# A change to a kernel

A Trainium2 kernel in raw Bass. Each change is traced through the code before it is run; then its result is given, and at the end why.

## The inputs

From the reference program:

~~~python
D_MODEL = 1024
BATCH = 1
SEQ = 2048
DEPTH = 1
GRID_W = 64
CTX_LEN = 256
N_HEADS = 8
N_KV_HEADS = 2
HEAD_DIM = 64
WINDOW = 128
BLOCK = 128
ROPE_BASE = 10000.0
M_HEADS = 4
M_DIM = 128
CHUNK = 128
CONV_W = 3
ATT_WIDTH = N_HEADS * HEAD_DIM
KV_WIDTH = N_KV_HEADS * HEAD_DIM
M_WIDTH = M_HEADS * M_DIM
MIX_WIDTH = ATT_WIDTH + M_WIDTH
IN_SPLITS = (ATT_WIDTH, KV_WIDTH, KV_WIDTH, M_WIDTH, M_WIDTH, M_WIDTH, M_WIDTH, 4 * M_HEADS)
IN_COLS = sum(IN_SPLITS)
N_EXPERTS = 16
EXPERT_FF = 512
CAPACITY = 2
EPS = 1e-6
NEG = -1e30
f32 = jnp.float32
D_MIX = D_MODEL
ATTN_HEADS = 4
QK_NOPE_DIM = 128
QK_ROPE_DIM = 64
QK_HEAD_DIM = QK_NOPE_DIM + QK_ROPE_DIM
V_HEAD_DIM = 128
ATTN_WIDTH = ATTN_HEADS * V_HEAD_DIM
Q_LORA_RANK = 256
KV_LORA_RANK = 128
ROPE_THETA = 10000.0
Q_BLOCK = 128
LRU_WIDTH = D_MIX - ATTN_WIDTH
LRU_HEADS = 4
LRU_BLOCK = LRU_WIDTH // LRU_HEADS
CONV_WIDTH = 4
LRU_C = 8.0
IN_PROJ_WIDTH = Q_LORA_RANK + KV_LORA_RANK + QK_ROPE_DIM + 2 * LRU_WIDTH
def setup_inputs(seed=0):
    out = dict(first_inputs(seed))
    for name, value in second_inputs(seed + 1).items():
        if name != "x":
            out[name + "_2"] = value
    return out
def setup_inputs(seed=0):
    import zlib
    import numpy as np
    out = dict(_drawn_inputs(seed))
    spreads = {}
    factors = {'norm1_w': 5.118,
     'norm2_w': 6.051,
     'q_norm_w': 8.0,
     'k_norm_w': 8.0,
     'sink': 8.0,
     'mlstm_norm_w': 5.51,
     'norm1_g_2': 3.895,
     'q_a_norm_2': 8.0,
     'kv_a_norm_2': 11.626,
     'q_norm_2': 8.0,
     'k_norm_2': 8.0,
     'lru_ba_2': 64.0,
     'lru_bx_2': 48.728,
     'attn_out_norm_2': 31.2,
     'lru_out_norm_2': 28.024,
     'b_router_group_2': 38.792,
     'b_router_expert_2': 45.272,
     'conv_b_2': 8.0,
     'norm2_g_2': 8.0}
    for name, (base, spread) in spreads.items():
        noise = np.random.default_rng([zlib.crc32(name.encode()), seed]).standard_normal(out[name].shape)
        drawn = base * np.exp(spread * noise) if base else spread * noise
        out[name] = __import__('jax').numpy.asarray(drawn.astype(out[name].dtype))
    for name, factor in factors.items():
        out[name] = (out[name] * factor).astype(out[name].dtype)
    return out
~~~

## The kernel

This version passes the check below. Parts that the changes do not touch are left out, as marked.

~~~python
from contextlib import ExitStack
import concourse.bass as bass
import numpy as np
from concourse import mybir
F32 = mybir.dt.float32
BF16 = mybir.dt.bfloat16
I32 = mybir.dt.int32
U32 = mybir.dt.uint32
ALU = mybir.AluOpType
ACT = mybir.ActivationFunctionType
AX = mybir.AxisListType.X
P = 128
D = 1024
# ... lines 14 to 94 left out
class SecondModulation:
    UNITS = Modulation.TURNS * KD
    RING, LENT = 10, 3
    def __init__(self, nc, stack, w_ada):
# ... lines 99 to 101 left out
        self.landed = [nc.alloc_semaphore(f"mod2_landed{j}") for j in range(self.RING)]
# ... lines 103 to 176 left out
class FirstWeights:
    def __init__(self, nc, stack, w_in, x_rows):
# ... lines 179 to 181 left out
        self.x_landed = [nc.alloc_semaphore(f"inp1_x_landed{j}") for j in range(2)]
        self.fm_landed, self.tm_landed = nc.alloc_semaphore("inp1_fm_landed"), nc.alloc_semaphore("inp1_tm_landed")
    def load(self, sp):
        for j in range(2):
            sp.dma_start(self.x[:, j, :], self.x_rows[j * P:(j + 1) * P, :]).then_inc(self.x_landed[j], 16)
# ... lines 187 to 334 left out
def first_projection(nc, K, groups, first_weights, late_mod, rope, q_norm, k_norm, taps, tm_out, qT_out, kT_out, conv_out, tm_k,
                     gate_rows):
    TB, G, D2 = 2, 256, M_DIM
    w, x, x_landed = first_weights.w, first_weights.x, first_weights.x_landed
# ... lines 339 to 362 left out
    with Stage(nc, "inp1") as s:
# ... lines 364 to 388 left out
        names = ("dch", "rooted", "x_scaled", "turned", "hT_ready", "unit", "fm_kept", "tm_kept",
                 "w_ready", "squared", "summed", "q_rooted", "qch", "rotated", "q_turned", "q_kept", "q_stored",
                 "zeroed", "edged", "cch", "conved", "silued", "scaled", "y_stored", "k_turned", "k_kept", "k_stored", "gated", "passed")
        (dch, rooted, x_scaled, turned, hT_ready, unit, fm_kept, tm_kept,
         w_ready, squared, summed, q_rooted, qch, rotated, q_turned, q_kept, q_stored,
# ... lines 394 to 419 left out
        def _(sp):
            def load(g, par, i, xs, A, B):
                for j in range(TB):
                    if late(g):
                        sp.wait_ge(turned, g * TB * 2 - TB * 2 + 2 * (j + 1))
                    sp.dma_start(x[:, j, :], xs[bass.ds(i * G + j * P, P), :]).then_inc(x_landed[j], 16)
# ... lines 426 to 447 left out
        def _(dve):
            def norm(g, par, i, xs, A, B):
                ch = Chain(dve, dch, g, 2 * TB)
                for j in range(TB):
                    dve.wait_ge(x_landed[j], g * 16 + 16)
# ... lines 453 to 459 left out
            def rotate(b, par):
                dve.wait_ge(tm_kept, b * NT + NT)
                for j in range(TB):
                    dve.tensor_tensor(qsq[:, j, :], tm[:, j, 0:W], tm[:, j, 0:W], ALU.mult).then_inc(squared, 1)
                    dve.wait_ge(squared, b * TB + (j + 1))
                    dve.tensor_reduce(qst[:, j, 0, :], qsq[:, j, :].rearrange("p (h d) -> p h d", d=HEAD), AX, ALU.add
                                      ).then_inc(summed, 1)
# ... lines 467 to 495 left out
            def rotate_keys(b, par):
# ... lines 497 to 501 left out
                for j in range(TB):
                    dve.tensor_reduce(qst[:, j, 0, HEADS:H], qsq[:, j, c].rearrange("p (h d) -> p h d", d=HEAD), AX, ALU.add
                                      ).then_inc(summed, 1)
# ... lines 505 to 588 left out
        def _(act):
# ... lines 590 to 602 left out
            def q_root(b):
                for j in range(TB):
                    act.wait_ge(summed, b * TB + (j + 1))
# ... lines 606 to 618 left out
            def q_root_ctx(b):
                act.wait_ge(summed, b * TB + TB)
# ... lines 621 to 827 left out
class OutWeights:
    def __init__(self, nc, stack, name, w_out, halves, first_place):
        self.nc, self.stack, self.name, self.view = nc, stack, name, w_out.rearrange("(k p) n -> p k n", p=P)
        self.half, self.ahead = [first_place], halves
        self.landed = [nc.alloc_semaphore(f"{name}_landed{h}") for h in range(2)]
# ... lines 833 to 846 left out
class OutRows:
    def __init__(self, nc, stack, name, layer, n_logits, rows_in, h_back, mo_rows, turned_in, x_in, norm_w, w_router, gate_row,
# ... lines 849 to 863 left out
        self.mix_landed, self.direct_landed, self.x_landed = (
            [nc.alloc_semaphore(f"{name}_{part}_landed{j}") for j in range(2)] for part in ("mix", "direct", "x"))
# ... lines 866 to 875 left out
    def load_x(self, sp, t, j):
        sp.dma_start(self.x[:, j, :], self.x_in[bass.ds(t * P, P), :]).then_inc(self.x_landed[j], 16)
# ... lines 878 to 911 left out
class ChunkRows:
    def __init__(self, nc, stack, tm_k, tm1):
# ... lines 914 to 917 left out
        self.landed = nc.alloc_semaphore("ml_kv_landed")
# ... lines 919 to 923 left out
def window_attention(nc, K, tm1, qT, kT, sink, att_out, chunk_rows, gate_rows, b_gates, steps, leaving):
# ... lines 925 to 930 left out
    with Stage(nc, "att") as s:
# ... lines 932 to 957 left out
        names = ("scored", "bounded", "exped", "turned", "keptA", "keptD", "r_kept", "mixed", "shifted", "sink_exped",
                 "summed", "r_ready", "done", "passed")
        (scored, bounded, exped, turned, keptA, keptD, r_kept, mixed, shifted, sink_exped,
         summed, r_ready, done, passed) = (s.sem(n) for n in names)
# ... lines 962 to 1104 left out
        def _(dve):
# ... lines 1106 to 1124 left out
            def body(n, j):
# ... lines 1126 to 1136 left out
                dve.tensor_tensor(sums[:, j, :], sums[:, j, :], es[:, j, :], ALU.add).then_inc(summed, 1)
                dve.wait_ge(summed, n * 2 + 1)
                dve.reciprocal(sums[:, j, :], sums[:, j, :]).then_inc(summed, 1)
                dve.wait_ge(summed, n * 2 + 2)
# ... lines 1141 to 1190 left out
class StepGates:
    PARTS = 3
    def __init__(self, nc, stack):
# ... lines 1194 to 1197 left out
        self.landed = nc.alloc_semaphore("ml_rows_landed")
class GateColumns:
    NC, H = ROWS // P, M_HEADS
    W = NC * H
    def __init__(self, nc, s, K, g, b_gates, banks, steps):
# ... lines 1203 to 1225 left out
        names = ("landed", "built", "dch", "shrunk", "exped", "logged", "forgot", "summed", "r_ready", "rowed", "scanned",
                 "backed", "kept", "turned", "topped", "argued", "all_exped", "mx_ready", "mx_rowed", "neg_ready", "placed", "parted")
        (self.landed, self.built, self.dch, self.shrunk, self.exped, self.logged, self.forgot, self.summed, self.r_ready,
# ... lines 1229 to 1269 left out
    def products(self, pe):
# ... lines 1271 to 1273 left out
        forgot, summed, built, r_ready, rowed, scanned = (self.forgot, self.summed, self.built, self.r_ready, self.rowed,
# ... lines 1275 to 1283 left out
        mm.then_inc(summed, 1)
# ... lines 1285 to 1318 left out
    def chain(self, dve):
# ... lines 1320 to 1323 left out
        dch, landed, shrunk, logged, forgot, summed = self.dch, self.landed, self.shrunk, self.logged, self.forgot, self.summed
# ... lines 1325 to 1339 left out
        dve.wait_ge(summed, 1)
# ... lines 1341 to 1701 left out
def out_projection(nc, name, K, layer, rows, make_rows, out_weights, scale2, shift2, n_logits, x_out, xn_out, logits_out, direct_rows,
# ... lines 1703 to 1713 left out
    with Stage(nc, name) as s:
# ... lines 1715 to 1718 left out
        xo = s.sb("xo", [P, 2, D])
# ... lines 1720 to 1738 left out
        mix_landed, direct_landed, x_landed = rows.mix_landed, rows.direct_landed, rows.x_landed
        x_stored = [s.sem(f"x_stored{j}") for j in range(2)]
        names = ("dch", "inverted", "msq", "rooted", "gated", "mix_ready", "turned", "mixT_ready", "made", "taken", "xsq",
                 "xrooted", "xn_ready", "xturned", "h2T_ready", "folding", "routed_across", "lgT_ready", "routed", "lg_ready",
                 "direct_scaled", "normed_scaled", "right_dve", "right_pool", "left_made", "parted", "summed", "x_added")
        (dch, inverted, msq, rooted, gated, mix_ready, turned, mixT_ready, made, taken, xsq,
         xrooted, xn_ready, xturned, h2T_ready, folding, routed_across, lgT_ready, routed, lg_ready,
         direct_scaled, normed_scaled, right_dve, right_pool, left_made, parted, summed, x_added) = (s.sem(n) for n in names)
# ... lines 1747 to 1758 left out
        def nth(t):
            return 16 * (t // 2 + 1)
# ... lines 1761 to 1763 left out
        def _(sp):
            def load_direct(t):
                q = t // 2
                if t >= 2:
                    sp.wait_ge(direct_landed[t % 2], nth(t - 2))
# ... lines 1769 to 1775 left out
            def load_x(t):
                if t < 4:
                    sp.wait_ge(taken, 2 * (t - 1))
                else:
                    sp.wait_ge(x_added, t - 3)
                rows.load_x(sp, t, t % 2)
            if early_choice:
                early_choice.load(sp)
            if not given:
                direct_rows.all_stored(sp)
                rows.load_direct(sp, 0, 0, 0)
                mix_rows.all_stored(sp)
                rows.load_mix(sp, 0, 0)
                rows.load_direct(sp, 1, 1, 1)
                sp.dma_start(nw[:, :], rows.norm_w.to_broadcast([P, 512])).then_inc(nw_landed, 16)
                rows.load_mix(sp, 1, 1)
            out_weights.load_rest(sp)
            if not given:
                rows.load_x(sp, 0, 0)
                sp.dma_start(wr[:, :, :], rows.w_router).then_inc(wr_landed, 16)
            if given:
                mix_rows.all_stored(sp)
            load_mix(2)
            load_direct(2)
            load_direct(3)
            load_mix(3)
            if not given:
                sp.wait_ge(direct_scaled, 2)
                sp.wait_ge(normed_scaled, 2)
                rows.load_x(sp, 1, 1)
            load_x(2)
            load_x(3)
            load_mix(4)
            load_mix(5)
            for q in range(1, PAIRS - 1):
                load_direct(2 * q + 2)
                load_direct(2 * q + 3)
                load_mix(2 * q + 4)
                load_x(2 * q + 2)
                load_mix(2 * q + 5)
                load_x(2 * q + 3)
            if ring:
                for n in range(ring.RING - ring.LENT):
                    ring.load(sp, n)
                sp.wait_ge(made, made_by(PAIRS - 1))
                for n in range(ring.RING - ring.LENT, ring.RING):
                    ring.load(sp, n)
        @block.vector
        def _(dve):
            NF = 5 if layer == 1 else 3
            def square_mix(t):
                j = t % 2
                ch = Chain(dve, dch, t, NF)
                hv = mix[:, j, :]
                dve.wait_ge(mix_landed[j], MIX_LOADS * (t // 2 + 1))
                if layer == 1:
                    ch.done(dve.tensor_tensor(hv, hv, h2[:, j, 0, :], ALU.add))
                ch.done(dve.tensor_tensor(sq[:, 0:512], hv, hv, ALU.mult))
                dve.tensor_reduce(st[:, j, 0, 0:NG], sq[:, 0:512].rearrange("p (g d) -> p g d", g=NG), AX, ALU.add
                                  ).then_inc(msq, 1)
            def scale_mix(t):
                j = t % 2
                ch = Chain(dve, dch, t, NF, NF - 3 if layer == 1 else NF - 2)
                hv = mix[:, j, :]
                hg = hv.rearrange("p (g d) -> p g d", g=NG)
                dve.wait_ge(rooted, t + 1)
                ch.done(dve.reciprocal(st[:, j, 2, 0:NG], st[:, j, 1, 0:NG]))
                if layer == 1:
                    dve.wait_ge(gated, t + 1)
                if t == 0:
                    dve.wait_ge(nw_landed, 16)
                ch.done(dve.tensor_tensor(hg, hg, st[:, j, 2, 0:NG].unsqueeze(2).to_broadcast([P, NG, GW]), ALU.mult))
                ins = dve.tensor_tensor(hv, hv, nw[:, :], ALU.mult)
                if layer == 1:
                    ch.done(ins)
                    ins = dve.tensor_tensor(hv, hv, h2[:, j, 1, :], ALU.mult)
                ins.then_inc(mix_ready, 1)
            def room(t):
                if t >= 2:
                    dve.wait_ge(x_stored[t % 2], 32 * (t // 2))
            def finish(t):
                j = t % 2
# ... lines 1858 to 1863 stand in the diff
                                         ).then_inc(xsq, 1)
                dve.wait_ge(xrooted, t + 1)
                dve.reciprocal(su[:, j, 2:3], su[:, j, 1:2]).then_inc(inverted, 1)
                dve.wait_ge(inverted, t + 1)
                if t >= 2:
                    dve.wait_ge(xturned, 2 * t - 2)
                dve.tensor_scalar(xn[:, j, :], xo[:, j, :], su[:, j, 2:3], None, ALU.mult).then_inc(xn_ready, 1)
            def first_rest(t):
                dve.wait_ge(made, t + 1)
                dve.wait_ge(x_landed[t], 16)
                for h in range(2):
                    dve.tensor_tensor(xo[:, t, cols[h]], psO[:, t, h, :], x[:, t, cols[h]], ALU.add).then_inc(taken, 1)
                finish(t)
            def join(q, i, to, other, done, n):
                dve.wait_ge(made, made_by(q, i))
                dve.wait_ge(parted, n)
                return dve.tensor_tensor(to, bank(q, i), other, ALU.add).then_inc(done, 1)
            dve.wait_ge(gr_landed, 16)
            dve.wait_ge(direct_weights_landed, 32)
            for h in range(2):
                dve.tensor_tensor(w_direct[:, :, cols[h]], w_direct[:, :, cols[h]], gr[:, cols[h]].unsqueeze(1).to_broadcast([P, KH, BANK]),
                                  ALU.mult).then_inc(direct_scaled, 1)
            for t in range(2):
                square_mix(t)
                scale_mix(t)
            dve.wait_ge(direct_scaled, 2)
            dve.tensor_tensor(t1, w_direct[:, :, cols[1]], w_direct[:, :, cols[0]], ALU.subtract).then_inc(right_dve, 1)
            square_mix(2)
            scale_mix(2)
            dve.wait_ge(normed_scaled, 2)
            dve.wait_ge(right_dve, 1)
            dve.tensor_tensor(t2, w_normed[:, :, cols[1]], t1, ALU.subtract).then_inc(right_dve, 1)
            square_mix(3)
            scale_mix(3)
            for t in range(2):
                first_rest(t)
            for q in range(1, PAIRS):
                a, b, c, d = (2 * q + n for n in range(4))
                more = q + 1 < PAIRS
                n = 4 * (q - 1)
                dve.wait_ge(made, made_by(q, P1))
                if q > 1:
                    dve.wait_ge(summed, 4 * q - 4)
                dve.tensor_copy(part[:, 0, :], bank(q, P1)).then_inc(parted, 1)
                room(a)
                join(q, P2, xo[:, 0, cols[0]], part[:, 0, :], summed, n + 1)
                if more:
                    square_mix(c)
                elif picks:
                    dve.wait_ge(lg_ready, EARLY_ROWS)
                    early_choice.add_bias(dve)
                join(q, P6, part[:, 1, :], part[:, 0, :], parted, n + 1)
                if more:
                    scale_mix(c)
                join(q, P7, part[:, 2, :], part[:, 1, :], parted, n + 2)
                if more:
                    square_mix(d)
                elif picks:
                    early_choice.choose_group(dve)
                join(q, P5, part[:, 3, :], part[:, 1, :], parted, n + 2)
                room(b)
                join(q, P5, xo[:, 1, cols[1]], part[:, 2, :], summed, n + 3)
                if more:
                    scale_mix(d)
                join(q, P3, xo[:, 0, cols[1]], part[:, 3, :], summed, n + 4)
                finish(a)
                join(q, P4, xo[:, 1, cols[0]], part[:, 2, :], summed, n + 4)
                finish(b)
            if picks:
                early_choice.choose_experts(dve)
        @block.scalar
        def _(act):
            def gate(t):
                if layer == 1:
                    j = t % 2
                    act.wait_ge(mix_landed[j], MIX_LOADS * (t // 2 + 1))
                    act.activation(h2[:, j, 1, :], h2[:, j, 1, :], ACT.Sigmoid).then_inc(gated, 1)
            def root_mix(t):
                j = t % 2
                act.wait_ge(msq, t + 1)
# ... lines 1944 to 2016 left out
        def _(pe):
# ... lines 2018 to 2030 left out
            def multiply(q, i, lhs, rhs):
# ... lines 2032 to 2036 left out
                elif i in (P2, P6, P7):
                    pe.wait_ge(summed, n - 3 + i)
                elif i == P3:
                    pe.wait_ge(summed, n + 1)
                else:
                    pe.wait_ge(parted, n + 1 if i == P5 else n + 2)
                for k in range(KH):
                    mm = pe.matmul(bank(q, i), lhs[:, k, :], rhs[:, k, :], start=(k == 0), stop=(k == KH - 1))
                mm.then_inc(made, 1)
            def turn(t):
                pe.wait_ge(mix_ready, t + 1)
                if t:
                    pe.wait_ge(mixT_ready, t)
                for k in range(4):
                    mm = pe.transpose(psM[:, k * P:(k + 1) * P], mix[:, t % 2, k * P:(k + 1) * P], K["ident"][:, :])
                mm.then_inc(turned, 1)
            def turn_xn(t):
                pe.wait_ge(xn_ready, t + 1)
                for q in range(2):
                    if t:
                        pe.wait_ge(h2T_ready, 2 * t + q - 1)
                    for k in range(4 * q, 4 * q + 4):
                        mm = pe.transpose(psX[:, q, (k % 4) * P:(k % 4 + 1) * P], xn[:, t % 2, k * P:(k + 1) * P], K["ident"][:, :])
                    mm.then_inc(xturned, 1)
            def route_across(t):
                pe.wait_ge(h2T_ready, 2 * t + 2)
                if t == 0:
                    pe.wait_ge(wr_landed, 16)
                    pe.wait_ge(folding, ACROSS - 1)
                else:
                    pe.wait_ge(lg_ready, t)
                for k in range(KD):
                    g = k % ACROSS
                    mm = pe.matmul(psL[g * W:(g + 1) * W, 0:P], wr[:, k, :], h2T[:, k, :], start=(k < ACROSS), stop=(k >= KD - ACROSS),
                                   tile_position=(0, g * W))
                mm.then_inc(routed_across, 1)
            def route(t):
                pe.wait_ge(lgT_ready, t + 1)
                pe.matmul(psL[:, 2 * P:2 * P + n_logits], lgT[:, :], fold[:, :], start=True, stop=True).then_inc(routed, 1)
            first_part(0)
            turn(0)
            first_part(1)
            turn(1)
            first_product(0)
            first_product(1)
            turn(2)
            turn(3)
            for q in range(1, PAIRS):
                a, b, c, d = (2 * q + n for n in range(4))
                more = q + 1 < PAIRS
                pe.wait_ge(direct_landed[0], nth(a))
                multiply(q, P1, direct_of(a), w_direct[:, :, cols[0]])
                turn_xn(a - 2)
                pe.wait_ge(mixT_ready, a + 1)
                multiply(q, P2, normed_of(a), w_normed[:, :, cols[0]])
                pe.wait_ge(left_made, 4 * q - 2)
                if q == 1:
                    pe.wait_ge(right_dve, 2)
                multiply(q, P6, left[:, 1, :, :], t2)
                route_across(a - 2)
                pe.wait_ge(left_made, 4 * q)
                if q == 1:
                    pe.wait_ge(right_pool, 2)
                multiply(q, P7, direct_of(b), w_direct[:, :, cols[1]])
                turn_xn(b - 2)
                route(a - 2)
                multiply(q, P5, left[:, 0, :, :], t1)
                if more:
                    turn(c)
                multiply(q, P3, left[:, 2, :, :], w_normed[:, :, cols[1]])
                route_across(b - 2)
                if more:
                    turn(d)
                multiply(q, P4, normed_of(b), t4)
                route(b - 2)
            for t in range(NT - 2, NT):
                turn_xn(t)
                route_across(t)
                route(t)
        @block.gpsimd
        def _(pool):
            def store(t):
                r = slice(t * P, (t + 1) * P)
# ... lines 2120 to 2130 stand in the diff
                    if g > 1:
                        pool.wait_ge(folding, g - 1)
                    pool.tensor_tensor(fold[:, :], total, K["ident"][:, g * W:g * W + n_logits], ALU.add).then_inc(folding, 1)
                    total = fold[:, :]
            def make_left(q):
                a, b = 2 * q, 2 * q + 1
                for j in range(2):
                    pool.wait_ge(direct_landed[j], nth(a))
                pool.wait_ge(mixT_ready, b + 1)
                if q > 1:
                    pool.wait_ge(made, made_by(q - 1, P5))
                pool.tensor_tensor(left[:, 0, :, :], direct_of(b), normed_of(b), ALU.add).then_inc(left_made, 1)
                pool.wait_ge(left_made, 4 * q - 3)
                pool.tensor_tensor(left[:, 1, :, :], left[:, 0, :, :], direct_of(a), ALU.subtract).then_inc(left_made, 1)
                pool.wait_ge(left_made, 4 * q - 2)
                if q > 1:
                    pool.wait_ge(made, made_by(q - 1, P3))
                pool.tensor_tensor(left[:, 2, :, :], normed_of(a), left[:, 1, :, :], ALU.subtract).then_inc(left_made, 1)
                pool.tensor_tensor(direct_of(b), direct_of(a), direct_of(b), ALU.subtract).then_inc(left_made, 1)
            if early_choice:
                early_choice.build(pool)
            build_fold()
            pool.wait_ge(gr_landed, 16)
            pool.wait_ge(normed_weights_landed, 32)
            for h in range(2):
                pool.tensor_tensor(w_normed[:, :, cols[h]], w_normed[:, :, cols[h]], gr[:, cols[h]].unsqueeze(1).to_broadcast([P, KH, BANK]),
                                   ALU.mult).then_inc(normed_scaled, 1)
            pool.wait_ge(normed_scaled, 2)
            pool.wait_ge(right_dve, 2)
            pool.tensor_tensor(t4, w_normed[:, :, cols[0]], t2, ALU.subtract).then_inc(right_pool, 1)
            make_left(1)
            pool.wait_ge(made, 2)
            pool.tensor_tensor(w_direct[:, :, cols[1]], w_normed[:, :, cols[1]], w_direct[:, :, cols[1]], ALU.subtract).then_inc(right_pool, 1)
# ... lines 2164 to 2173 stand in the diff
            store(NT - 1)
            for j in range(2):
                pool.wait_ge(x_stored[j], 16 * NT)
def choose_rows(nc, K, lg, rows_out, gates_out, mod, mod_arrays, x_rows, w_gate, shared):
    T, E = SEQ // P, EXPERTS1
    A, HALVES = P // E, T * E // P
    B = CAP // 16
    ROUNDS, LAST = 15, 30
    SPLIT = 11
    CH, TC = 4, T // 4
    assert B == 16 and A * HALVES == T
    with Stage(nc, "choose") as s:
        red = s.sb("red", [P, T, 3])
        own = s.sb("own", [P, HALVES * P])
        junk = s.sb("junk", [P, 3, HALVES * P], BF16)
        thr = s.sb("thr", [P, 1], I32)
        high = s.sb("high", [P, 1], I32)
        part = s.sb("part", [P, 3], I32)
        first_low = s.sb("first_low", [P, 3], I32)
        digits = s.sb("digits", [P, 3])
        sums = s.sb("sums", [P, 2])
        base = s.sb("base", [P, 3])
        cand = s.sb("cand", [P, 3], I32)
        cnt = s.sb("cnt", [P, 4])
        round_cnt = s.sb("round_cnt", [P, 3], BF16)
        round_peers = s.sb("round_peers", [P, P], BF16)
        passing = s.sb("passing", [P, 3])
        more = s.sb("more", [P, 2])
        peers = s.sb("peers", [P, A, E])
        ahead = s.sb("ahead", [P, A, E])
        above = s.sb("above", [P, HALVES * P])
        same = s.sb("same", [P, HALVES, P])
        upto = s.sb("upto", [P, HALVES, P])
        need = s.sb("need", [P, 4])
        sel = s.sb("sel", [P, HALVES * P])
        place = s.sb("place", [P, HALVES * P])
        at = s.sb("at", [P, T * E], I32)
        parts = s.sb("parts", [P, 2, T * E], I32)
        digit = s.sb("digit", [P, 2, T * E], BF16)
        ones = s.sb("ones", [P, P])
        iota = s.sb("iota", [P, 16], BF16)
        lane = s.sb("lane", [P, 1])
        tile = s.sb("tile", [P, T], BF16)
        hot = s.sb("hot", [P, 2, T * E, 16], BF16)
        val = s.sb("val", [P, 2, T * E, 16], BF16)
        group = s.sb("group", [P, A])
        num = s.sb("num", [P, 2, A, 16])
        got = s.sb("got", [P, 2, 16])
        rows = s.sb("rows", [16, 8, E, 2], I32)
        psT = s.ps("psT", [P, BANK])
        psC = s.ps("psC", [P, BANK])
        psF = s.ps("psF", [P, BANK])
        psM = s.ps("psM", [P, Modulation.TURNS, BANK])
        names = ("dch", "begun", "made", "exped", "shares_ready", "gates_stored", "turned", "counted", "summed", "lch", "final_counted",
                 "final_summed", "sel_counted", "base_ready", "placed", "back", "hot_ready", "lane_ready", "tile_ready",
                 "late_tile_ready", "found", "got_ready", "got_turned", "rows_ready", "rows_landed", "grouped")
        (dch, begun, made, exped, shares_ready, gates_stored, turned, counted, summed, lch, final_counted,
         final_summed, sel_counted, base_ready, placed, back, hot_ready, lane_ready, tile_ready,
         late_tile_ready, found, got_ready, got_turned, rows_ready, rows_landed, grouped) = (s.sem(n) for n in names)
        block = s.block()
        mod.join(s, *mod_arrays, [psM[:, g, :] for g in range(Modulation.TURNS)])
        def flat(ap):
            return ap.rearrange("p t e -> p (t e)")
        def chunk(ap, c):
            return ap[:, c * TC * E:(c + 1) * TC * E, :]
        @block.sync
        def _(sp):
            mod.load_small(sp)
            for n in range(mod.RING, mod.UNITS):
                mod.load(sp, n)
                if n == mod.RING + 3:
                    sp.wait_ge(shares_ready, 1)
                    sp.dma_start(gates_out.rearrange("(t p) e -> p t e", p=P), lg[:, :, :]).then_inc(gates_stored, 16)
            shared.load_gate(sp, w_gate)
            sp.wait_ge(rows_ready, 1)
            sp.dma_start(rows_out[:, :, :].rearrange("p e r -> p (e r)"), rows[:, :, :, :].rearrange("l a e r -> l a (e r)")
                         ).then_inc(rows_landed, 16)
            mod.put(sp)
            mod.all_stored(sp)
            sp.wait_ge(gates_stored, 16)
# ... lines 2254 to 2305 left out
        def _(pe):
# ... lines 2307 to 2315 left out
            for r in range(ROUNDS):
                pe.wait_ge(counted, 3 * (r + 1))
                pe.matmul(psC[:, 0:3], round_peers[:, :], round_cnt[:, :], start=True, stop=True).then_inc(summed, 1)
# ... lines 2319 to 2355 left out
        def _(dve):
# ... lines 2357 to 2371 left out
            for r in range(ROUNDS):
# ... lines 2373 to 2382 left out
                dve.wait_ge(summed, r + 1)
# ... lines 2384 to 2690 left out
def second_projection(nc, K, x_in, scale1, shift1, columns_in, positions, pos_row, inv, q_a_norm, kv_a_norm, w_q_b, w_kv_b, q_norm, k_norm,
# ... lines 2692 to 2710 left out
    with Stage(nc, "inp2") as s:
# ... lines 2712 to 2770 left out
        x_landed = [s.sem(f"x_landed{j}") for j in range(TB)]
# ... lines 2772 to 2789 left out
        def _(sp):
            def load(g):
                for j in range(TB):
                    if late(g):
                        sp.wait_ge(turned, g * (2 * TB) - 2 * TB + 2 * (j + 1))
                    sp.dma_start(x[:, j, :], x_in[bass.ds(g * G + j * P, P), :]).then_inc(x_landed[j], 16)
# ... lines 2796 to 2827 left out
        def _(dve):
            def norm(g):
                ch = Chain(dve, dch, g, 2 * TB)
                for j in range(TB):
                    dve.wait_ge(x_landed[j], g * 16 + 16)
# ... lines 2833 to 3363 left out
class FirstHead:
    def __init__(self, nc, columns, T_in, v_in, first):
# ... lines 3366 to 3369 left out
        self.landed, self.v_landed = nc.alloc_semaphore("head0_landed"), nc.alloc_semaphore("head0_v_landed")
# ... lines 3371 to 3763 left out
class Ring:
    def __init__(self, nc, stack, w_up, w_down):
# ... lines 3766 to 3768 left out
        self.landed = [nc.alloc_semaphore(f"moe2_landed{j}") for j in range(SLOTS2)]
# ... lines 3770 to 4113 left out
    still = np.concatenate([np.ones((CTX, 2 * n_freq)), np.zeros((CTX, 2 * n_freq))], 1)
# ... lines 4115 to 4159 left out
~~~

## The check

Each version is built for the chip and then run in the instruction-level simulator with its race detector on. The run must end, and the outputs must be finite and agree with the reference within bounds. A version can fail by a data race, a semaphore race, a deadlock, NaN or inf, wrong values, a read of memory that it has not written, or a refusal by the build. The simulator fills memory that was never written with NaN and refuses most reads of bytes that still belong to an earlier tile.

## Change 1, to the kernel above

~~~diff
--- before.py
+++ after.py
@@ -1858,6 +1858,9 @@
                 if t < 2:
                     dve.wait_ge(taken, 2 * t + 2)
                 else:
+                    dve.wait_ge(summed, 2 * t - 1 + j)
+                    dve.wait_ge(x_landed[j], nth(t))
+                    dve.tensor_tensor(xo[:, j, :], xo[:, j, :], x[:, j, :], ALU.add).then_inc(x_added, 1)
                     dve.wait_ge(x_added, t - 1)
                 dve.tensor_tensor_reduce(out=sq[:, :], in0=xo[:, j, :], in1=xo[:, j, :], scale=1.0 / D,
                                          scalar=0.0, op0=ALU.mult, op1=ALU.add, accum_out=su[:, j, 0:1]
@@ -2120,11 +2123,6 @@
                 pool.wait_ge(xn_ready, t + 1)
                 pool.dma_start(x_out[r, :], xo[:, t % 2, :]).then_inc(x_stored[t % 2], 16)
                 pool.dma_start(xn_out[r, 0:D], xn[:, t % 2, :]).then_inc(x_stored[t % 2], 16)
-            def add_x(t):
-                q, j = t // 2, t % 2
-                pool.wait_ge(summed, 4 * q if j else 4 * q - 1)
-                pool.wait_ge(x_landed[j], nth(t))
-                pool.tensor_tensor(xo[:, j, :], xo[:, j, :], x[:, j, :], ALU.add).then_inc(x_added, 1)
             def build_fold():
                 total = K["ident"][:, 0:n_logits]
                 for g in range(1, ACROSS):
@@ -2164,10 +2162,8 @@
             store(0)
             for q in range(1, PAIRS):
                 store(2 * q - 1)
-                add_x(2 * q)
                 if q + 1 < PAIRS:
                     make_left(q + 1)
-                add_x(2 * q + 1)
                 if q == PAIRS - 1:
                     pool.drain()
                 store(2 * q)
~~~

### Trace

1. The diff by hunk.
 - Hunk 1, `finish(t)` on VectorE, for t >= 2: adds a wait on `summed` for `2 * t - 1 + j`, a wait on `x_landed[j]` for `nth(t)`, and an in-place add of `x[:, j, :]` into `xo[:, j, :]` that increments `x_added`. The existing `x_added` wait follows.
 - Hunk 2: removes the GpSimd helper `add_x`, with its `summed` wait of `4 * q if j else 4 * q - 1`, its `x_landed` wait and its `x_added` increment.
 - Hunk 3: removes the calls `add_x(2 * q)` and `add_x(2 * q + 1)` from the GpSimd loop.

2. Operands of the added `tensor_tensor`. Both inputs and the output are SBUF views over all partitions (`xo` is `[P, 2, D]`, and `x` is loaded from P rows), so no PSUM port or start quadrant issue arises. The add is legal on VectorE.

3. Does x arrive before the read? For t=2, `nth(2)` = 16*(1+1) = 32, which is the second load on `x_landed[0]`. `load_x(2)` waits `taken` >= 2 and `load_x(3)` waits `taken` >= 4, and both come from `first_rest`. For t=4, `nth(4)` = 48, and `load_x(4)` waits `x_added` >= 1, which the t=2 add supplies. The full multiple of 16 per slot is awaited and only one load per slot is in flight, since slot reuse waits for the add of t-2. This closes on `sp.wait_ge(x_added, t - 3)`.

4. `x_added` counting. The add for t=2 brings it to 1 and the wait is for t - 1 = 1. For t=3 it would be 2 against a wait for 2. The increment precedes the wait on the same queue, so `x_added` itself blocks nothing. That wait also protects the read of `xo` by `tensor_tensor_reduce`, since the pipeline alone does not make a same-engine read-after-write safe.

5. Who increments `summed`, and how often? In the VectorE loop, with n = 4*(q-1), the joins whose `done` is `summed` are P2 into `xo[:, 0, cols[0]]`, the second P5 into `xo[:, 1, cols[1]]`, P3 into `xo[:, 0, cols[1]]` and P4 into `xo[:, 1, cols[0]]`. The other joins and the copy increment `parted`. That is four per q, so `summed` ends round q at 4q. The next round's `dve.wait_ge(summed, 4 * q - 4)` agrees: for q=2 it asks for 4. The removed helper agrees too, asking 4q - 1 for row a and 4q for row b.

6. First trip, q=1, a=2, b=3. P2 brings `summed` to 1, P5 to 2, P3 to 3. `finish(2)` has j=0 and waits for 2*2 - 1 + 0 = 3. That is met, and covers both halves of `xo` slot 0. The code then issues `join(q, P4, ...)`, bringing `summed` to 4.

7. `finish(3)` has j=1. Does `2 * t - 1 + j` equal the old threshold of 4? It is 2*3 - 1 + 1 = 6. With t = 2q + 1 it is 4q + 2, two above the round's total. The value at this point is 4.

8. Can anything else bring 4 to 6? The next increments are P2 and the second P5 of q=2, both on VectorE behind this wait. The printed TensorE lines only wait on `summed` and increment `made`, `turned`, `xturned`, `routed_across` and `routed`; the printed GpSimd lines increment `left_made`, `right_pool`, `folding` and `x_stored`. Parts of the ScalarE block and of `multiply` are left out, but an extra increment there would contradict the exact 4q accounting in step 5. So the VectorE queue waits for work queued behind itself.

9. Middle and last trips. At q=2, b=5, the wait would be 10 against a total of 8. At q=PAIRS-1 it would be 4*(PAIRS-1)+2 against 4*(PAIRS-1), with no later round at all. The surplus is two in every round; the last would hang even if earlier ones were passed.

10. Effect on the others. `xn_ready` stays at 3, so GpSimd stops at `pool.wait_ge(xn_ready, t + 1)` in `store(3)`, and TensorE stops at the latest in `turn_xn(3)`, which needs 4. Neither can release VectorE.

11. Is a race met earlier? The `xo` slot 0 add in `finish(2)` is ordered after P2 and P3 by `summed` >= 3. The store of row 2 waits `xn_ready` >= 3, produced after the add. Slot reuse by row 4 goes through `room(4)`, never reached. Dropping the GpSimd adds removes their accesses, waits and increment on that engine; `make_left` keeps its own waits on `direct_landed`, `mixT_ready`, `made` and `left_made`. No race or unwritten read appears before the stall.

12. Weighing: the single fault is the threshold for odd rows, certain on every schedule. VectorE is expected to stop in `finish(3)` of the first output projection run, awaiting 6 with `summed` at 4, and the run should end as a deadlock.

Verdict before the run: it deadlocks (chance of passing: 2 in 100).

### Result

The version deadlocked.

~~~text
DeadlockException: Deadlock detected!
simulate(): machine quiescent with 6 timeline(s) still parked — deadlock:
  Core 0: DVE waits for an instruction of its own.
  The program has branches, so an instruction said to be still to come may never run.
  Core 0: DVE is stuck at I-8370 (EventSemaphore, just before kernel.py:1863): out1_summed (Sem163) is 4 and must be >= 6. DVE I-8385 (TensorTensor, kernel.py:1883) would add 1, but comes 10 instructions after this wait, on the same engine; 23 more instructions would add to it.
  Core 0: PE is stuck at I-9383 (EventSemaphore, just before kernel.py:2073): out1_h2T_ready (Sem151) is 4 and must be >= 6. ACT I-8887 (Activation, kernel.py:1965) would add 1, but comes 5 instructions after I-8881, where ACT is stuck; 27 more instructions would add to it.
  Core 0: SP is stuck at I-8118 (DMACopy, kernel.py:877): out1_x_added (Sem164) is 1 and must be >= 2. DVE I-8371 (TensorTensor, kernel.py:1863) would add 1, but comes 1 instruction after I-8370, where DVE is stuck; 12 more instructions would add to it.
  Core 0: ACT is stuck at I-8881 (Activation, kernel.py:1958): out1_xsq (Sem147) is 3 and must be >= 4. DVE I-29967 (ISA, kernel.py:1865) would add 1, but comes 3 instructions after I-8370, where DVE is stuck; 12 more instructions would add to it.
  Core 0: PL is stuck at I-10015 (DMACopy, kernel.py:2124): out1_xn_ready (Sem149) is 3 and must be >= 4. DVE I-8378 (TensorScalarPtr, kernel.py:1873) would add 1, but comes 6 instructions after I-8370, where DVE is stuck; 12 more instructions would add to it.
~~~

## Trying a fix

Step 7 found it: the message's `out1_summed` is 4 and must be >= 6, the odd-row threshold from `2 * t - 1 + j` in `finish(3)`. The removed helper's 4q - 1 and 4q equal `2 * t - 1 - j`, so only the sign of `j` needs mending.

~~~diff
--- before.py
+++ after.py
@@ -1859,5 +1859,5 @@
                     dve.wait_ge(taken, 2 * t + 2)
                 else:
-                    dve.wait_ge(summed, 2 * t - 1 + j)
+                    dve.wait_ge(summed, 2 * t - 1 - j)
                     dve.wait_ge(x_landed[j], nth(t))
                     dve.tensor_tensor(xo[:, j, :], xo[:, j, :], x[:, j, :], ALU.add).then_inc(x_added, 1)
~~~

Row 2q now waits for 4q - 1, row 2q + 1 for 4q; both counts come from joins already issued, and they cover both halves of the `xo` slot. The x loads still follow `x_added` of two rows before. The remaining risk is a stall through the left-out waits of `load_mix` or `load_direct`, or an ordering once given by the GpSimd add. It looks small, since VectorE already waited for that add in `finish`. Chance of passing: 93 in 100.

The patched version passed the check.

The run confirms that both thresholds are reachable and that no left-out wait stalls the run; the patched version was not run on a chip. The patch cures the fault and gives up nothing: the add stays on VectorE with its `summed` wait. One phrase of the forecast is too wide: "The x loads still follow `x_added` of two rows before" holds from row 4; rows 2 and 3 wait on `taken`.

## Why change 1 failed

The deciding rule, the increments issued before a wait against its threshold, comes from the code. Before the change the wait stood in `add_x` on GpSimd, with the right totals, and VectorE, having issued the P4 join, met the odd row's add only through `x_added`. The Trainium skill's page on TensorE makes VectorE's queue strict FIFO, so a chip would hang too (not run).

The trace in hindsight. The trace's forecast was right, and by the real cause; the patched version, which changes only that threshold, passed. Steps 5 and 7 decided it and hold. Step 8's list of what the printed GpSimd lines increment leaves out `normed_scaled`, which does not touch `summed`.

Step 8 left open whether unprinted ScalarE or `multiply` lines also increment `summed`. The message settles this: the value is 4 and 24 increments are still to come, 28 in all, which is four in each of seven rounds. The message's count for `x_added`, 1 + 13 = 14, is two in each of the same seven rounds, so no unprinted line adds to `summed`. Step 10 put TensorE's stop "at the latest in `turn_xn(3)`". The reported wait for `h2T_ready` >= 6 fits the earlier `route_across(2)`, where 2*2 + 2 = 6, so the bound holds. Its GpSimd stop matches `xn_ready` 3 against 4. Step 12 named the first output projection, and the `out1_` names confirm it.

To carry over. When an engine takes over work whose wait counts increments made by that same engine, recompute the threshold for both the even and the odd row of a pair, and compare it with the increments issued before the wait.
